# A change to a kernel

A Trainium2 kernel in raw Bass. Each change is traced through the code before it is run; then its result is given, and at the end why.

## The inputs

From the reference program:

~~~python
D_MODEL = 2048
BATCH = 1
SEQ = 256
DEPTH = 2
N_A = (DEPTH + 1) // 2
N_B = DEPTH - N_A
D_RNN = D_MODEL
LRU_BLOCK = 256
N_BLK = D_RNN // LRU_BLOCK
CONV_W = 4
LRU_C = 8.0
N_HEADS = D_MODEL // 128
NOPE_D = 128
ROPE_D = 64
QK_D = NOPE_D + ROPE_D
V_D = 128
Q_LORA = 512
KV_LORA = 512
ROPE_THETA = 10000.0
Q_BLOCK = 128
D_FF = ((8 * D_MODEL // 3 + 255) // 256) * 256
NORM_EPS = 1e-6
kernel_name = "yoco_rglru_mla_hybrid"
_drawn_inputs = setup_inputs
def setup_inputs(seed: int = 0) -> dict:
    key = jax.random.key(seed)
    ks = jax.random.split(key, 32)
    f32 = jnp.float32
    def w(k, shape, fan_in):
        return jax.random.normal(k, shape, f32) * (fan_in ** -0.5)
    def gain(k, shape):
        return 1.0 + 0.02 * jax.random.normal(k, shape, f32)
    def bias(k, shape):
        return 0.02 * jax.random.normal(k, shape, f32)
    x = jax.random.normal(ks[0], (BATCH, SEQ, D_MODEL), f32)
    offset = jax.random.randint(ks[1], (BATCH, 1), 0, 1024, dtype=jnp.int32)
    positions = offset + jnp.arange(SEQ, dtype=jnp.int32)[None, :]
    u = jax.random.uniform(ks[2], (N_A, D_RNN), f32, minval=0.9, maxval=0.999)
    a0 = u ** (1.0 / LRU_C)
    lru_lambda = jnp.log(a0) - jnp.log1p(-a0)
    return {
        "x": x,
        "positions": positions,
        "norm_mix": gain(ks[3], (DEPTH, D_MODEL)),
        "norm_ffn": gain(ks[4], (DEPTH, D_MODEL)),
        "lru_w_in": w(ks[5], (N_A, D_MODEL, 2 * D_RNN), D_MODEL),
        "lru_b_in": bias(ks[6], (N_A, 2 * D_RNN)),
        "lru_conv_w": w(ks[7], (N_A, CONV_W, D_RNN), CONV_W),
        "lru_conv_b": bias(ks[8], (N_A, D_RNN)),
        "lru_w_gate": w(ks[9], (N_A, N_BLK, LRU_BLOCK, 2 * LRU_BLOCK), LRU_BLOCK),
        "lru_b_gate": bias(ks[10], (N_A, N_BLK, 2 * LRU_BLOCK)),
        "lru_lambda": lru_lambda,
        "lru_w_out": w(ks[11], (N_A, D_RNN, D_MODEL), D_RNN),
        "lru_b_out": bias(ks[12], (N_A, D_MODEL)),
        "kv_norm_in": gain(ks[13], (D_MODEL,)),
        "w_dkv": w(ks[14], (D_MODEL, KV_LORA + ROPE_D), D_MODEL),
        "kv_latent_norm": gain(ks[15], (KV_LORA,)),
        "w_ukv": w(ks[16], (KV_LORA, N_HEADS, NOPE_D + V_D), KV_LORA),
        "k_norm": gain(ks[17], (QK_D,)),
        "w_dq": w(ks[18], (N_B, D_MODEL, Q_LORA), D_MODEL),
        "q_latent_norm": gain(ks[19], (N_B, Q_LORA)),
        "w_uq": w(ks[20], (N_B, Q_LORA, N_HEADS, QK_D), Q_LORA),
        "q_norm": gain(ks[21], (N_B, QK_D)),
        "w_o": w(ks[22], (N_B, N_HEADS * V_D, D_MODEL), N_HEADS * V_D),
        "ffn_w_in": w(ks[23], (DEPTH, D_MODEL, 2 * D_FF), D_MODEL),
        "ffn_w_out": w(ks[24], (DEPTH, D_FF, D_MODEL), D_FF),
    }
def setup_inputs(seed=0):
    import zlib
    import numpy as np
    out = dict(_drawn_inputs(seed))
    spreads = {}
    factors = {'norm_mix': 4.633,
     'norm_ffn': 2.833,
     'lru_b_gate': 8.0,
     'kv_norm_in': 8.0,
     'kv_latent_norm': 8.0,
     'k_norm': 8.0,
     'q_latent_norm': 8.0,
     'q_norm': 8.0,
     'lru_b_out': 2.974}
    for name, (base, spread) in spreads.items():
        noise = np.random.default_rng([zlib.crc32(name.encode()), seed]).standard_normal(out[name].shape)
        drawn = base * np.exp(spread * noise) if base else spread * noise
        out[name] = __import__('jax').numpy.asarray(drawn.astype(out[name].dtype))
    for name, factor in factors.items():
        out[name] = (out[name] * factor).astype(out[name].dtype)
    return out
~~~

## The kernel

This version passes the check below. Parts that the changes do not touch are left out, as marked.

~~~python
from contextlib import ExitStack
import numpy as np
import concourse.bass as bass
from concourse import mybir
F32 = mybir.dt.float32
F32R = mybir.dt.float32r
I32 = mybir.dt.int32
ALU = mybir.AluOpType
ACT = mybir.ActivationFunctionType
AX = mybir.AxisListType
P = 128
SEQ = 256
NT = SEQ // P
D = 2048
KT = D // P
FF = 5632
W = 512
KC = 4
FB = FF // W
# ... lines 20 to 32 left out
C_LOUT = C_GEL + 16
C_UP0 = C_LOUT + 16
# ... lines 35 to 38 left out
C_WO = C_PAIR + 2 * PAIRS
C_UP1 = C_WO + 16
C_DOWN1 = C_UP1 + 8 * FB
CHUNKS = C_DOWN1 + 4 * FB
DOWN_C = (C_LOUT, C_DOWN0, C_WO, C_DOWN1)
DOWN_G = (4, 2 * FB, 4, 2 * FB)
DOWN_G0 = (0, 4, 4 + 2 * FB, 8 + 2 * FB)
HI0 = {"x": 0, "lru": 16, 0: 80, 1: 96, "mix": 112, 2: 128}
LO0 = {"x": 0, 0: 16, 1: 32, "mix": 48, 2: 64}
G_MIX0, G_FFN0, G_KV, G_MIX1, G_FFN1, G_CKV, G_CQ, G_KN, G_QN = 0, 16, 32, 48, 64, 80, 84, 88, 89
ROWS_A = 90
B_IN, CONV_W, CONV_B = 0, 32, 96
# ... lines 51 to 67 stand in the diff
    return 4 * g if g < 2 else 8 + 4 * (g % 2)
TWO_PI = (6.28125, float(np.floor((2 * np.pi - 6.28125) * 2 ** 20) / 2 ** 20))
TWO_PI += (float(2 * np.pi - sum(TWO_PI)),)
PI_DOWN = 3.1415925
def build_program(nc, a, out):
    x, positions = a["x"], a["positions"]
    ctx = ExitStack()
    with ctx:
        def sb(name, shape, dt=F32, stack=ctx):
            return stack.enter_context(nc.sbuf_tensor(name, shape, dt))
        def sem(name):
            return ctx.enter_context(nc.semaphore(name))
        h = sb("h", [P, NT, D])
        act = sb("act", [P, KT, 2, SEQ], F32R)
        act_hi, act_lo = (act[:, :, part, :] for part in range(2))
        with nc.sbuf_tensor("raw", [P, 4, KC, W], F32) as raw_t:
            pass
        raw_lo_t = sb("raw_lo", [P, 4, KC, W], F32R)
        w_hi_t = sb("w_hi", [P, 4, KC, W], F32R)
        with nc.sbuf_tensor("t_raw", [P, LO_TILES, W], F32) as t_raw:
            pass
        w_lo_t = sb("w_lo", [P, LO_TILES, W], F32R)
# ... lines 90 to 97 stand in the diff
        utmp = sb("utmp", [P, 4, 260])
        ident = sb("ident", [P, P])
        mask = sb("mask", [P, 3 * P])
# ... lines 101 to 113 left out
        with nc.sbuf_tensor("feat", [P, 4 * FB, SEQ], F32) as feat:
# ... lines 115 to 133 left out
        with ExitStack() as over:
            sb("feat_0_19", [P, 20, SEQ], F32, over)
            bout = sb("bout", [P, D], F32, over)
            rows = sb("rows", [P, 3, P], F32, over)
            sp = sb("sp", [P, 6, KT], F32, over)
            diag = sb("diag", [P, NT, P], F32, over)
# ... lines 140 to 147 stand in the diff
        cq = flat[:, 5 * SEQ:5 * SEQ + NT * Q_LORA].rearrange("p (t d) -> p t d", t=NT)
        gate_in = [gtmp[:, t, :].rearrange("p (a b) -> p a b", a=2) for t in range(NT)]
        gate_in += [utmp[:, 2 * t:2 * t + 2, 0:SEQ] for t in range(NT)]
# ... lines 151 to 155 left out
        SS_X, SS_D, SS_T, RS = 0, 2, 10, 12
# ... lines 157 to 161 left out
        w0_in = [sem(f"w0_in{kk}") for kk in range(KC - 1)]
# ... lines 163 to 170 left out
        w_hi_done = sem("w_hi_done")
        w_lo_done = sem("w_lo_done")
        chunk_used = sem("chunk_used")
# ... lines 174 to 194 left out
        rstd_done = sem("rstd_done")
        ms_done = sem("ms_done")
# ... lines 197 to 231 left out
        side_copied = sem("side_copied")
# ... lines 233 to 237 left out
        g_sum = sem("g_sum")
        g_sum_hi = sem("g_sum_hi")
# ... lines 240 to 245 stand in the diff
        p1_done = sem("p1_done")
        u_step = sem("u_step")
        u_done = sem("u_done")
        c_gate = sem("c_gate")
# ... lines 250 to 309 left out
        def _(sp_):
# ... lines 311 to 390 left out
        def col(row_tile, c):
            return cols[:, row_tile, c:c + 1]
        def stat(c, n=1):
            return stats[:, c:c + n]
        gain = {"x": G_MIX0, 0: G_FFN0, 1: G_KV, "mix": G_MIX1, 2: G_FFN1}
        def hT_bank(kind, b, q):
            return ps[((4, 5), (6, 7), (0, 2), (1, 3))[b][q // 2] if kind == 1 else 2 * b + q // 2]
        def hT_psum(kind, b, q):
            return hT_bank(kind, b, q)[:, (q % 2) * SEQ:(q % 2 + 1) * SEQ]
# ... lines 400 to 419 left out
        def gate_block_done(eng, n):
            if n % 2:
                eng.wait_ge(chunk_used, C_GATE + n // 2 + 1)
            else:
                eng.wait_ge(gate_half, n // 2 + 1)
        def source_ready(eng, d, g):
            if d == 0:
                eng.wait_ge(y_done, g + 1)
            elif d == 2:
                eng.wait_ge(o_done, 2 * g + 2)
            else:
                eng.wait_ge(gT_act, g % FB + (FB * (d // 2) + 1))
        def chunk_size(n):
            if C_DKV <= n < C_DQ:
                return 2 * DKV
# ... lines 435 to 451 stand in the diff
            banks = banks_of((half + d) % 2 == 1)[0]
            return banks if d % 2 else [banks[n] for n in (0, 2, 1, 3)]
# ... lines 454 to 458 left out
        def _(act):
            A = nc.scalar
            def split(m, s, of_pair=False):
# ... lines 462 to 465 left out
                if not (isinstance(m, int) and m == 0):
                    act.wait_ge(chunk_used, 4 * m + s - 3)
                A.activation(flat_chunk(w_hi, s, size), flat_chunk(raw, s, size), ACT.Copy).then_inc(w_hi_done, 1)
            def act_tiles(kind, b):
                if kind != "x":
                    act.wait_ge(hT_mm, kind * NB + b + 1)
                for q in range(4):
                    k = 4 * b + q
                    if kind == "x":
# ... lines 475 to 484 stand in the diff
                                     ACT.Copy).then_inc(hT_copied, 1)
            def squares(d, b):
# ... lines 487 to 493 left out
            def stationary(d, g, slot):
                source_ready(act, d, g)
                if d in (1, 3):
                    act.wait_ge(chunk_used, DOWN_C[d] + (2 * g - 2 if g >= 4 else 2 * g - 6))
                elif d == 2:
                    act.wait_ge(chunk_used, C_PAIR if g < 2 else DOWN_C[d] - (g == 2))
                else:
                    act.wait_ge(chunk_used, DOWN_C[d] - 3 + g)
                A.activation(act_hi[:, slot:slot + 4, :], feat[:, 4 * (g % FB):4 * (g % FB) + 4, :],
                             ACT.Copy).then_inc(st_hi, 1)
# ... lines 504 to 509 left out
            def split_sums(m, s, q, e, tiles=UP_TILES, g_no=None):
                b21, b12 = tiles[1], tiles[2]
                first = slice(0, b21 + 1, b21)
                act.wait_ge(chunk_used, 4 * m + s - 3)
                if g_no is not None:
                    act.wait_ge(g_sum, g_no + 1)
                    j = g_no % (2 * len(DOWN_SUMS)) % 3
                    A.activation(s_hi[:, j, :, :], s_raw[:, j, :, :], ACT.Copy).then_inc(g_sum_hi, 1)
                act.wait_ge(raw_in[s], 16 * m + 16)
                A.activation(w_hi[s][:, first, :], raw[s][:, first, :], ACT.Copy)
                A.activation(w_hi[s][:, 3, :], raw[s][:, 3, :], ACT.Copy)
                act.wait_ge(t_sum, 3 * q + 1)
                A.activation(sum_hi_tiles(e)[:, 0:2, :], sum_tiles(t_raw, e)[:, 0:2, :], ACT.Copy).then_inc(sum_hi, 1)
                act.wait_ge(t_sum, 3 * q + 2)
                A.activation(w_hi[s][:, b12, :], raw[s][:, b12, :], ACT.Copy).then_inc(sum_hi, 1)
                act.wait_ge(t_sum, 3 * q + 3)
                A.activation(sum_hi_tiles(e)[:, 2, :], sum_tiles(t_raw, e)[:, 2, :], ACT.Copy).then_inc(w_hi_done, 1)
# ... lines 527 to 535 left out
            def two_pass(f):
                d = 2 * f + 1
                c0 = DOWN_C[d]
                def p1_out(n, half):
                    act.wait_ge(chunk_used, c0 + n + 1)
                    act.wait_ge(h_shared, 2 * f + half)
                    A.activation(gtmp[:, 0, :], banks_of(half == 0)[1][0][:, :], ACT.Copy).then_inc(p1_done, 1)
# ... lines 543 to 579 left out
                        squares(d, 1)
                    split((DOWN_C[d] + n + 4) // 4, n % 4)
                into_next(d, DOWN_C[d] + KT)
# ... lines 583 to 598 stand in the diff
                        if u in (3, 4) and isinstance(i, int) and i == FB - 1:
                            stationary(d + 1, u - 3, act_slot(u - 3))
# ... lines 601 to 614 stand in the diff
                    if u == 3:
                        act.wait_ge(side_done, f + 1)
                        A.activation(s_hi, side, ACT.Copy).then_inc(side_hi, 1)
                    if u == 7:
                        act.wait_ge(chunk_used, c0 + 8)
                        act.wait_ge(rstd_done, d + 1)
# ... lines 621 to 632 stand in the diff
                act.wait_ge(w0_in[kk] if kk < KC - 1 else raw_in[0], 16)
                A.activation(w_hi[0][:, kk, :], raw[0][:, kk, :],
                             ACT.Copy).then_inc(w_hi_done if kk == KC - 1 else w0_hi, 1)
            def first_tile(k):
                act.wait_ge(xT_mm, k + 1)
                A.activation(act_hi[:, k, :], xT_psum(0, k), ACT.Copy,
                             scale=col(0, gain["x"] + k)).then_inc(act_hi_done, 1)
            def half_split(s, half):
                act.wait_ge(raw_in[s] if half else half_in[s], 16)
                two = slice(2 * half, 2 * half + 2)
                A.activation(w_hi[s][:, two, :], raw[s][:, two, :],
                             ACT.Copy).then_inc(w_hi_done if half else half_hi, 1)
# ... lines 645 to 660 left out
            def rec_hi_block(n):
# ... lines 662 to 666 left out
                A.activation(rec_split[:, n % 4, 0, :, :], feat[:, 2 * n:2 * n + 2, :], ACT.Copy).then_inc(rec_hi, 1)
            for n in range(C_REC, C_GATE):
                j = n // 4
                if n == 5:
                    act.wait_ge(lam_done, 1)
                    A.activation(sp[:, 1, :], sp[:, 0, :], ACT.Exp, scale=-1.0).then_inc(lam_exp, 1)
# ... lines 673 to 696 left out
            def decay_tiles(k0):
# ... lines 698 to 703 left out
                for k in range(k0, k0 + 4):
                    A.activation(feat[:, 32 + k % 8, :], feat[:, 16 + k, :], ACT.Exp,
                                 scale=decay[:, 0, k:k + 1]).then_inc(a_done, 1)
# ... lines 707 to 710 left out
                for k in range(k0, k0 + 4):
                    A.activation(feat[:, 16 + k, :], feat[:, 16 + k, :], ACT.Tanh,
                                 scale=decay[:, 1, k:k + 1]).then_inc(tanh_done, 1)
# ... lines 714 to 743 left out
            for j in range(8):
# ... lines 745 to 750 left out
                for k in (2 * j, 2 * j + 1):
                    A.activation(act_hi[:, k, :], feat[:, k, :], ACT.Copy,
                                 scale=col(0, G_MIX1 + k)).then_inc(act_hi_done, 1)
                if j == 7:
                    act.wait_ge(rstd_done, 2)
                    act.wait_ge(act_lo_done, LO0["mix"] + 16)
                    for t in range(NT):
                        for hf in range(2):
                            A.activation(ckr[:, t, hf * HALF:(hf + 1) * HALF], ps[4 + 2 * hf + t][:, 0:HALF], ACT.Copy,
                                         scale=stat(RS + 4 + t)).then_inc(ckr_done, 1)
# ... lines 761 to 769 left out
            def latent_hi(i, g0):
                act.wait_ge(cT_mm, i + 1)
                for q in range(LT):
                    A.activation(act_hi[:, 4 * i + q, :], latent_psum(i, q), ACT.Copy,
                                 scale=col(0, g0 + q)).then_inc(c_hi, 1)
# ... lines 775 to 786 left out
            def pair(m, u, live=True, mid=True, old=True, first=False, group=None):
# ... lines 788 to 813 left out
                if mid:
                    act.wait_ge(t_mm, p)
                    A.activation(knT[:, :, :].rearrange("p e s -> p (e s)"), ps[4][:, :], ACT.Copy, scale=col(0, G_KN))
                    A.activation(qnT[:, :, :].rearrange("p e s -> p (e s)"), ps[5][:, :], ACT.Copy,
                                 scale=col(0, G_QN)).then_inc(t_act, 1)
# ... lines 819 to 829 left out
                if old:
                    act.wait_ge(o_mm, p - 1)
                    A.activation(feat[:, bass.ds(2 * p - 4, 2), :], ps[7][:, :].rearrange("p (e s) -> p e s", e=2),
                                 ACT.Copy).then_inc(o_done, 1)
# ... lines 834 to 852 left out
        def _(dve):
            V = nc.vector
            def split(m, s, of_pair=False, to=w_lo):
# ... lines 856 to 858 left out
                dve.wait_ge(w_hi_done, 4 * m + s + 1)
                V.tensor_tensor(flat_chunk(to, s, size), flat_chunk(raw, s, size),
                                flat_chunk(w_hi, s, size).bitcast(F32), ALU.subtract).then_inc(w_lo_done, 1)
            def lo_tile(k, src, g):
                return V.scalar_tensor_tensor(out=act_lo[:, k, :], in0=src, scalar=g,
                                              in1=act_hi[:, k, :].bitcast(F32), op0=ALU.mult, op1=ALU.subtract)
            def act_tiles(kind, b):
                for q in range(4):
                    k = 4 * b + q
                    if kind == "x":
                        dve.wait_ge(act_hi_done, k + 1)
                    elif q % 2 == 0:
# ... lines 871 to 891 stand in the diff
                V.tensor_tensor(t4, b12, b21, ALU.add).then_inc(t_sum, 1)
            def split_sums(m, s, q, e):
                dve.wait_ge(sum_hi, 2 * q + 1)
                V.tensor_tensor(sum_tiles(w_lo_t, e)[:, 0:2, :], sum_tiles(t_raw, e)[:, 0:2, :],
                                sum_hi_tiles(e)[:, 0:2, :].bitcast(F32), ALU.subtract)
                dve.wait_ge(sum_hi, 2 * q + 2)
                dve.wait_ge(t_sum, 3 * q + 3)
                V.tensor_tensor(flat_chunk(raw_lo, s, KC * W), flat_chunk(raw, s, KC * W),
                                flat_chunk(w_hi, s, KC * W).bitcast(F32), ALU.subtract)
                dve.wait_ge(w_hi_done, 4 * m + s + 1)
                V.tensor_tensor(sum_tiles(w_lo_t, e)[:, 2, :], sum_tiles(t_raw, e)[:, 2, :],
                                sum_hi_tiles(e)[:, 2, :].bitcast(F32), ALU.subtract).then_inc(w_lo_done, 1)
            def shared_add(shared, n_p1, n_done):
                n = 2 * n_p1
                dve.wait_ge(p1_done, n_p1 + 1)
                V.tensor_tensor(mix[:, 0, :], gtmp[:, 0, :], shared[2][:, :], ALU.add).then_inc(u_step, 1)
                dve.wait_ge(u_step, n + 1)
                V.tensor_tensor(gtmp[:, 1, :], mix[:, 0, :], shared[3][:, :], ALU.add).then_inc(u_step, 1)
                dve.wait_ge(u_step, n + 2)
                V.tensor_tensor(mix[:, 1, :], gtmp[:, 1, :], shared[1][:, :], ALU.add)
                V.tensor_tensor(mix[:, 0, :], mix[:, 0, :], shared[1][:, :], ALU.add).then_inc(u_done, 1)
                dve.wait_ge(u_done, n_done + 1)
            def down_sums(f, n):
                d, g_no = 2 * f + 1, down_sum_no(n)
                v, o, j = n % PASS_UNITS, 2 * len(DOWN_SUMS) * f + g_no, g_no % 3
                m, s = (DOWN_C[d] + n) // 4, n % 4
                dve.wait_ge(gT_act, FB * f + v // 2 + 1)
                dve.wait_ge(chunk_used, 4 * m + s - 3)
                a11, a21 = feat[:, 2 * v, 0:P], feat[:, 2 * v, P:SEQ]
                a12, a22 = feat[:, 2 * v + 1, 0:P], feat[:, 2 * v + 1, P:SEQ]
                V.tensor_tensor(s_raw[:, j, 0, :], a22, a21, ALU.subtract).then_inc(g_sum_step, 1)
                V.tensor_tensor(s_raw[:, j, 2, :], a11, a21, ALU.subtract)
                dve.wait_ge(g_sum_step, 2 * o + 1)
                V.scalar_tensor_tensor(out=s_raw[:, j, 1, :], in0=s_raw[:, j, 0, :], scalar=-1.0, in1=a11,
                                       op0=ALU.mult, op1=ALU.subtract).then_inc(g_sum_step, 1)
                dve.wait_ge(g_sum_step, 2 * o + 2)
                V.tensor_tensor(s_raw[:, j, 3, :], a12, s_raw[:, j, 1, :], ALU.add).then_inc(g_sum, 1)
                sums(m, s, down_unit_no(f, n), g_no % 2, DOWN_TILES)
# ... lines 930 to 942 left out
            def results_to_h(d, half, units):
                result = pass_banks(d, half)
# ... lines 945 to 983 left out
            def two_pass(f):
# ... lines 985 to 996 left out
                for n in range(DOWN_UNITS - 4):
# ... lines 998 to 1006 left out
                    if n + 4 < DOWN_UNITS and down_sum(n + 4):
                        down_sums(f, n + 4)
# ... lines 1009 to 1012 left out
                    into_next(d, DOWN_C[d] + DOWN_UNITS, PASS_UNITS)
            def up(f, c0, d):
# ... lines 1015 to 1029 stand in the diff
                    dve.wait_ge(chunk_used, 8 * i + (c0 + 8))
                    for t in range(NT):
                        V.tensor_tensor(gtmp[:, t, :], gtmp[:, t, :], result[2 * t][:, :], ALU.add).then_inc(c_gate, 1)
                    for t in range(NT):
                        k = V.tensor_tensor(mix[:, t, :], result[2 * t + 1][:, :], mix[:, t, :], ALU.subtract)
                    k.then_inc(r_done, 1)
                    dve.wait_ge(r_done, i + S_BLOCKS * f)
                    dve.wait_ge(silu_done, i + (FB * f + 1))
# ... lines 1038 to 1066 stand in the diff
                        V.tensor_tensor(side[:, :, 2, :], a11, a21, ALU.subtract).then_inc(u_done, 1)
                        dve.wait_ge(u_side, 2 * f + 1)
                        V.scalar_tensor_tensor(out=side[:, :, 1, :], in0=side[:, :, 0, :], scalar=-1.0, in1=a11,
                                               op0=ALU.mult, op1=ALU.subtract).then_inc(u_side, 1)
                        dve.wait_ge(u_side, 2 * f + 2)
                        V.tensor_tensor(side[:, :, 3, :], a12, side[:, :, 1, :], ALU.add).then_inc(side_done, 1)
                    if u == 4:
# ... lines 1074 to 1093 stand in the diff
                ins.then_inc(prep, 1)
                dve.wait_ge(prep, n_prep[0])
# ... lines 1096 to 1106 left out
            def columns(n, r, c0, c1, bank):
                dve.wait_ge(cols_mm, n)
                V.tensor_copy(cols[:, r, c0:c1], bank[:, c0:c1]).then_inc(cols_done, 1)
            def first_split(kk):
                if kk < KC - 1:
                    dve.wait_ge(w0_hi, kk + 1)
                else:
                    dve.wait_ge(w_hi_done, 1)
                V.tensor_tensor(w_lo[0][:, kk, :], raw[0][:, kk, :], w_hi[0][:, kk, :].bitcast(F32),
                                ALU.subtract).then_inc(w_lo_done if kk == KC - 1 else w0_lo, 1)
            def first_tile(k):
                dve.wait_ge(act_hi_done, k + 1)
                lo_tile(k, xT_psum(0, k), col(0, gain["x"] + k)).then_inc(act_lo_done, 1)
            def half_split(s, half):
                if half:
                    dve.wait_ge(w_hi_done, s + 1)
# ... lines 1123 to 1125 left out
                V.tensor_tensor(w_lo[s][:, two, :], raw[s][:, two, :], w_hi[s][:, two, :].bitcast(F32),
                                ALU.subtract).then_inc(w_lo_done if half else half_lo, 1)
# ... lines 1128 to 1421 left out
        def _(pool):
            G = nc.gpsimd
# ... lines 1424 to 1441 left out
            def rstd(ss, rs, n, width, signal):
                step(G.tensor_scalar(stat(rs, n), stat(ss, n), 1.0 / width, EPS, ALU.mult, ALU.add))
                G.tensor_tensor(stat(rs, n), stat(rs, n), minus_half[:, 0:n], ALU.pow).then_inc(signal, 1)
            pool.wait_ge(w_lo_done, 2)
# ... lines 1446 to 1450 left out
            pool.dma_start(bout[:, :], a["lru_b_out"][0:1, :].broadcast_to([P, D])).then_inc(bout_in, 16)
            pool.wait_ge(bout_in, 16)
            for t in range(NT):
                i = G.tensor_tensor(h[:, t, :], h[:, t, :], bout[:, :], ALU.add)
            i.then_inc(bout_added, 1)
            pool.wait_ge(sin_done, 1)
            for kind in range(2):
                for t in range(NT):
                    for half in range(2):
                        cut = slice(32 * half, 32 * half + 32)
                        other = slice(32 - 32 * half, 64 - 32 * half)
                        G.tensor_tensor(rope_c[:, kind, t, cut], ang[:, 7, t, :], rope_g[:, kind, cut], ALU.mult)
# ... lines 1463 to 1471 stand in the diff
            step(G.memset(qrT[0:ROPE, 1, :], 0.0))
            G.memset(stat(POOL_SLOT), 0.0).then_inc(qz_done, 1)
            pool.wait_ge(c_sq, 1)
            rstd(SS_C, RS_C, 2, KV_LORA, c_rstd)
            for t in range(NT):
                for e in range(2):
                    step(G.tensor_scalar(stat(SS_KR4 + 2 * t + e), stat(SS_KR + t), 1.0, QK * EPS, ALU.mult, ALU.add))
            pool.wait_ge(cq_sq, 2)
            rstd(SS_Q, RS_Q, 2, Q_LORA, c_rstd)
            with pool.Fori(0, PAIRS) as p:
                for n, (ss_ready, ss, more, rs, signal) in enumerate((
                        (k_ss, SS_K, SS_KR4, RS_K, k_rs), (q_ss, SS_QH, QK_EPS4, RS_QH, q_rs))):
                    pool.wait_ge(ss_ready, p + 1)
                    G.tensor_tensor(stat(rs, 4), stat(ss, 4), stat(more, 4), ALU.add).then_inc(pair_step, 1)
                    pool.wait_ge(pair_step, 4 * p + (2 * n + 1))
                    G.tensor_tensor(stat(rs, 4), stat(rs, 4), stat(INV_QK4, 4), ALU.mult).then_inc(pair_step, 1)
                    pool.wait_ge(pair_step, 4 * p + (2 * n + 2))
# ... lines 1489 to 1494 stand in the diff
            def products(outs, k, t_of, s, kk, c0, width, first, last):
                for t in range(NT):
                    hi, lo = (buf[:, k, t * P:(t + 1) * P] for buf in (act_hi, act_lo))
                    passes = ((hi, w_hi), (hi, w_lo), (lo, w_hi))
                    for n, (x_part, w_part) in enumerate(passes):
                        wp = t_of(w_part, s, kk)[:, c0:c0 + width]
                        i = T.matmul(outs[t], x_part, wp, start=first and n == 0, stop=last and n == 2)
                return i
            def chunk_rows(buf, s, kk):
                return buf[s][:, kk, :]
            def chunk(m, s, outs, k0, first, last, width=W, rows_of=chunk_rows, between=None, at=2, low_parts=0):
                pe.wait_ge(w_lo_done, 4 * m + s + 1)
# ... lines 1507 to 1512 left out
                i.then_inc(chunk_used, 1)
# ... lines 1514 to 1521 left out
            def transpose_g(n, banks):
                pe.wait_ge(g_done, n)
                for q in range(4):
                    for t in range(NT):
                        i = T.transpose(banks[q // 2][:, (q % 2) * SEQ + t * P:(q % 2) * SEQ + (t + 1) * P],
                                        gtmp[:, t, q * P:(q + 1) * P], ident[:, :])
                i.then_inc(gT_mm, 1)
# ... lines 1529 to 1534 left out
            def plain_unit(s, k0, result, first, last, ks=(0, 1), tiles=UP_TILES, lo=raw_lo, halves=(0, 1)):
                for kk in ks:
                    for t in range(NT):
                        for half in halves:
                            w = tuple(buf[s][:, tiles[2 * half + kk], :] for buf in (w_hi, lo))
                            i = product(result[2 * t + half], x_tile(k0 + kk, t), w, first and kk == 0,
                                        last and kk == 1)
                return i
# ... lines 1543 to 1551 left out
            def sum_unit(s, e, j, k0, result, shared, first, last, gT_needed, tiles=UP_TILES):
                own = [tuple(buf[s][:, n, :] for buf in (w_hi, raw_lo)) for n in tiles]
                t1, t3, t4 = ((sum_hi_tiles(e)[:, n, :], sum_tiles(w_lo_t, e)[:, n, :]) for n in range(3))
                s1, s2, s3, s4 = ((s_hi[:, j, r, :], s_lo[:, j, r, :]) for r in range(4))
                b11, b21, t2, b22 = own
                product(result[0], x_tile(k0 + 1, 0), b21, False, False)
                product(result[2], x_tile(k0 + 1, 1), t4, False, False)
                product(result[1], s4, b22, False, False)
                product(shared[2], s2, t2, first, last)
                product(shared[3], s3, t3, first, last)
                if first:
                    pe.wait_ge(gT_act, gT_needed)
# ... lines 1564 to 1583 stand in the diff
                        e.then_inc(chunk_used, 1)
                for u in range(8):
                    pe.wait_ge(act_lo_done, LO0[d] + max(8, 2 * u + 2))
                    pe.wait_ge(w_lo_done, c0 + u + 1)
# ... lines 1588 to 1596 stand in the diff
                for n in units:
                    if half == 0:
                        pe.wait_ge(w_lo_done, DOWN_C[d] + n + 1)
                    i = plain_unit(n, tile_of(d, 0, n), pass_banks(d, 0), n == 0, False, tiles=DOWN_TILES, lo=w_lo, halves=(half,))
                    if half:
                        i.then_inc(chunk_used, 1)
            def projection_unit(d, n, between=None):
                half, v = divmod(n, KT // 2)
                s, k0, result = n % 4, tile_of(d, half, v), pass_banks(d, half)
# ... lines 1606 to 1612 left out
                pe.wait_ge(w_lo_done, DOWN_C[d] + n + 1)
# ... lines 1614 to 1624 left out
                i.then_inc(chunk_used, 1)
# ... lines 1626 to 1628 left out
            def two_pass(f):
                d = 2 * f + 1
                for n in range(DOWN_UNITS):
                    half, v = divmod(n, PASS_UNITS)
                    result, shared = banks_of(half == 0)
                    s, k0 = n % 4, act_slot(n // 2) + 2 * (n % 2)
                    if v == 0:
                        pe.wait_ge(u_done, (FB + 2) * f + FB + half)
# ... lines 1637 to 1868 left out
def kernel(**inputs):
# ... lines 1870 to 1880 left out
    result = run_bass_kernel_spmd(nc, [feeds], core_ids=[0])
    return result.results[0]["out"]
~~~

## The check

Each version is built for the chip and then run in the instruction-level simulator with its race detector on. The run must end, and the outputs must be finite and agree with the reference within bounds. A version can fail by a data race, a semaphore race, a deadlock, NaN or inf, wrong values, a read of memory that it has not written, or a refusal by the build. The simulator fills memory that was never written with NaN and refuses most reads of bytes that still belong to an earlier tile.

## Change 1, to the kernel above

~~~diff
--- before.py
+++ after.py
@@ -51,17 +51,24 @@
 ROWS_B = 112
 B_GATE, LAM = 0, 32
 ROWS_C = 48
-LO_TILES = 18
 LO_AT = (0, 10, 6, 14)
 SIDE_AT = 12
-S_UNITS = (2, 4, 6)
+UP_SUMS = ((2, 4, 6), (2, 3, 5, 6))
+UP_PLACE = ({2: 1, 4: 0, 6: 1}, {2: 0, 3: 1, 5: 0, 6: 1})
+SIDE_UNITS = (2, 3, 4, 5, 6)
+SIDES = len(SIDE_UNITS)
+LO_TILES = SIDE_AT + 2 * SIDES
+FIRST_SUM, LAST_SUM = 2, 6
 S_BLOCKS = FB - 1
 PASS_UNITS = 2 * FB
 DOWN_UNITS = 2 * PASS_UNITS
 DOWN_SUMS = (2, 5, 7, 10, 12, 15, 17)
 UP_TILES, DOWN_TILES = (0, 1, 2, 3), (0, 2, 1, 3)
 SUM_BLOCKS = S_BLOCKS + 2
-SUMS = len(S_UNITS) * S_BLOCKS + 2 * len(DOWN_SUMS)
+POOL_UNITS = 2 * (FB - 2)
+TWO_BLOCKS = len(UP_SUMS[0]) + len(UP_SUMS[1])
+UP_TOTAL = TWO_BLOCKS * S_BLOCKS // 2
+SUMS = UP_TOTAL + 2 * len(DOWN_SUMS)
 def wo_slot(g):
     return (4 * g + 8) % KT
 def act_slot(g):
@@ -90,8 +97,8 @@
         raw, raw_lo, w_hi = ([t[:, s, :, :] for s in range(4)] for t in (raw_t, raw_lo_t, w_hi_t))
         w_lo = [w_lo_t[:, LO_AT[s]:LO_AT[s] + KC, :] for s in range(4)]
         def side_tiles(t, r):
-            return t[:, SIDE_AT + 3 * r:SIDE_AT + 3 * r + 3, :].rearrange("p a n -> p (a n)").rearrange(
-                "p (j r c) -> p j r c", j=3, r=4)
+            return t[:, SIDE_AT + SIDES * r:SIDE_AT + SIDES * (r + 1), :].rearrange("p a n -> p (a n)").rearrange(
+                "p (j r c) -> p j r c", j=SIDES, r=4)
         s_hi, s_lo = side_tiles(w_lo_t, 0), side_tiles(w_lo_t, 1)
         s_raw = side_tiles(t_raw, 1)
         gtmp = sb("gtmp", [P, NT, W])
@@ -140,8 +147,9 @@
             ones = sb("ones", [P, P], F32, over)
         feat = sb("feat_all", [P, 4 * FB, SEQ])
         flat = feat[:, :, :].rearrange("p a b -> p (a b)")
-        side_a = feat[:, 32:38, :].rearrange("p (j k) s -> p j k s", j=3)
-        side = feat[:, 38:44, :].rearrange("p a s -> p (a s)").rearrange("p (j r c) -> p j r c", j=3, r=4)
+        side_a = feat[:, 44 - 4 * SIDES:44 - 2 * SIDES, :].rearrange("p (j k) s -> p j k s", j=SIDES)
+        side = feat[:, 44 - 2 * SIDES:44, :].rearrange("p a s -> p (a s)").rearrange(
+            "p (j r c) -> p j r c", j=SIDES, r=4)
         mix = utmp[:, :, :].rearrange("p a b -> p (a b)")[:, 0:2 * W].rearrange("p (t w) -> p t w", t=NT)
         xn = flat[:, 0:NT * D].rearrange("p (t d) -> p t d", t=NT)
         ckr = flat[:, 0:NT * DKV].rearrange("p (t d) -> p t d", t=NT)
@@ -240,6 +248,7 @@
         g_sum_lo = sem("g_sum_lo")
         bank_done = sem("bank_done")
         h_shared = sem("h_shared")
+        pool_lo = sem("pool_lo")
         out_ready = sem("out_ready")
         t_sum = sem("t_sum")
         sum_hi = sem("sum_hi")
@@ -435,17 +444,27 @@
             return KC * 2 * QK if C_PAIR <= n < C_WO and n % 2 else KC * W
         def flat_chunk(buf, s, size):
             return buf[s].rearrange("p k n -> p (k n)")[:, 0:size]
-        def is_sum(i, u):
-            return u in S_UNITS and not (isinstance(i, int) and i in (0, FB))
-        def unit_no(f, i, u):
-            return 3 * i + (SUMS * f - 3 + S_UNITS.index(u))
+        def block_after(at):
+            return (0, 0) if at is None else (at[0], 1) if at[1] == 0 else (at[0] + 1, 0)
+        def place_user(par, u):
+            same = [v for v in UP_SUMS[par] if u - 4 < v < u and UP_PLACE[par][v] == UP_PLACE[par][u]]
+            return same[-1] if same else None
+        def is_sum(at, u):
+            return at is not None and u in UP_SUMS[at[1]]
+        def unit_no(f, at, u):
+            j, par = at
+            return TWO_BLOCKS * j + (SUMS * f + par * len(UP_SUMS[0]) + UP_SUMS[par].index(u))
+        def odd_tiles(buf, s):
+            return buf[s][:, 1:KC:2, :]
+        def pool_lo_needed(f, i, u):
+            return 2 * i + (POOL_UNITS * f + u - 3)
         def down_sum(n):
             return n % PASS_UNITS in DOWN_SUMS
         def down_sum_no(n):
             half, v = divmod(n, PASS_UNITS)
             return len(DOWN_SUMS) * half + DOWN_SUMS.index(v)
         def down_unit_no(f, n):
-            return SUMS * f + 3 * S_BLOCKS + down_sum_no(n)
+            return SUMS * f + UP_TOTAL + down_sum_no(n)
         def banks_of(odd):
             return (ps[4:8], ps[0:4]) if odd else (ps[0:4], ps[4:8])
         def pass_banks(d, half):
@@ -475,10 +494,10 @@
                         act.wait_ge(xT_mm, k + 1)
                     A.activation(act_hi[:, k, :], xT_psum(b, q) if kind == "x" else hT_psum(kind, b, q), ACT.Copy,
                                  scale=col(0, gain[kind] + k)).then_inc(act_hi_done, 1)
-                    if kind in (0, 2) and b and q == 1:
+                    if kind in (0, 2) and q % 2 and k // 2 in SIDE_UNITS:
                         for n in range(2):
-                            i = A.activation(side_a[:, b - 1, n, :], hT_psum(kind, b, n), ACT.Copy,
-                                             scale=col(0, gain[kind] + 4 * b + n))
+                            i = A.activation(side_a[:, SIDE_UNITS.index(k // 2), n, :], hT_psum(kind, b, q - 1 + n),
+                                             ACT.Copy, scale=col(0, gain[kind] + k - 1 + n))
                         i.then_inc(side_copied, 1)
                     if kind == 1 and q % 2:
                         A.activation(feat[:, k - 1:k + 1, :].rearrange("p a b -> p (a b)"), hT_bank(1, b, q)[:, :],
@@ -583,16 +602,19 @@
             def up(f, c0, d):
                 def silu(t, src):
                     return A.activation(gtmp[:, t, :], src, ACT.Silu, scale=stat(RS + 2 * (d + 1) + t))
-                def following(i, u):
-                    i, u = i + u // 4, (u + 4) % 8
+                def following(i, at, u):
+                    if u >= 4:
+                        i, at = i + 1, block_after(at)
+                    u = (u + 4) % 8
                     if isinstance(i, int) and i == FB:
                         down_split(f, u)
-                    elif is_sum(i, u):
-                        split_sums(2 * i + ((c0 + u) // 4), u % 4, unit_no(f, i, u), u % 4 // 2)
+                    elif is_sum(at, u):
+                        split_sums(2 * i + ((c0 + u) // 4), u % 4, unit_no(f, at, u), UP_PLACE[at[1]][u])
                     else:
                         split(2 * i + ((c0 + u) // 4), u % 4)
-                def body(i, odd):
-                    result, shared = banks_of(odd)
+                def body(j, par):
+                    i, at = 2 * j + (1 + par), (j, par)
+                    result, shared = banks_of(par == 0)
                     for u in range(8):
                         if u == 0:
                             gT_out(i - 1, i + FB * f, shared[0:2])
@@ -601,14 +623,14 @@
                         if u == 6:
                             act.wait_ge(chunk_used, 8 * i + (c0 + 7))
                             A.activation(gtmp[:, 0, :], shared[0][:, :], ACT.Copy).then_inc(p1_done, 1)
-                            following(i, 5)
+                            following(i, at, 5)
                         if u == 7:
                             for t in range(NT):
                                 act.wait_ge(c_gate, 2 * i + (2 * S_BLOCKS * f - 1 + t))
                                 k = silu(t, gtmp[:, t, :])
                             k.then_inc(silu_done, 1)
                         if u != 5:
-                            following(i, u)
+                            following(i, at, u)
                 for u in range(8):
                     if u == 1:
                         act_tiles(d, 3)
@@ -621,12 +643,12 @@
                         for t in range(NT):
                             k = silu(t, ps[2 * t][:, :])
                         k.then_inc(silu_done, 1)
-                    following(0, u)
+                    following(0, None, u)
                 with act.Fori(0, S_BLOCKS // 2 - 1) as j:
-                    body(2 * j + 1, True)
-                    body(2 * j + 2, False)
-                body(FB - 2, True)
-                body(FB - 1, False)
+                    body(j, 0)
+                    body(j, 1)
+                body(S_BLOCKS // 2 - 1, 0)
+                body(S_BLOCKS // 2 - 1, 1)
             dst, src = vec_loads[0]
             act.dma_start(dst, src, allow_slow_non_contiguous=True).then_inc(vec_in, 16)
             def first_split(kk):
@@ -871,21 +893,24 @@
                         dve.wait_ge(act_hi_done, HI0[kind] + k + 2)
                         if kind == 1:
                             dve.wait_ge(hT_copied, k // 2 + 1)
-                        elif b and q == 0:
-                            dve.wait_ge(side_copied, 3 * (kind // 2) + b)
+                        elif k // 2 in SIDE_UNITS:
+                            dve.wait_ge(side_copied, SIDES * (kind // 2) + SIDE_UNITS.index(k // 2) + 1)
                     lo_tile(k, xT_psum(b, q) if kind == "x" else hT_psum(kind, b, q),
                             col(0, gain[kind] + k)).then_inc(act_lo_done, 1)
             def stationary(g, slot, n):
                 dve.wait_ge(st_hi, n)
                 V.tensor_tensor(act_lo[:, slot:slot + 4, :], feat[:, 4 * (g % FB):4 * (g % FB) + 4, :],
                                 act_hi[:, slot:slot + 4, :].bitcast(F32), ALU.subtract).then_inc(st_lo, 1)
-            def sums(m, s, q, e, tiles=UP_TILES):
-                b11, b21, b12, b22 = (raw[s][:, n, :] for n in tiles)
+            def sums(m, s, q, e, tiles=UP_TILES, behind=None):
+                _, b21, b12, b22 = (raw[s][:, n, :] for n in tiles)
                 dve.wait_ge(raw_in[s], 16 * m + 16)
                 dve.wait_ge(chunk_used, 4 * m + s - 3)
+                if behind is not None:
+                    dve.wait_ge(chunk_used, behind)
                 t13, t4 = sum_tiles(t_raw, e)[:, 0:2, :], sum_tiles(t_raw, e)[:, 2, :]
-                V.tensor_tensor(t13[:, 0, :], b11, b12, ALU.add)
-                V.tensor_tensor(t13[:, 1, :], b12, b22, ALU.add).then_inc(t_sum, 1)
+                first = raw[s][:, tiles[0]:tiles[2] + 1:tiles[2] - tiles[0], :]
+                second = raw[s][:, tiles[2]:tiles[3] + 1:tiles[3] - tiles[2], :]
+                V.tensor_tensor(t13, first, second, ALU.add).then_inc(t_sum, 1)
                 dve.wait_ge(t_sum, 3 * q + 1)
                 V.tensor_tensor(b12, t13[:, 0, :], b22, ALU.add).then_inc(t_sum, 1)
                 dve.wait_ge(t_sum, 3 * q + 2)
@@ -1015,15 +1040,23 @@
                 def gated(t, src):
                     return V.scalar_tensor_tensor(out=gtmp[:, t, :], in0=src, scalar=stat(RS + 2 * (d + 1) + t),
                                                   in1=gtmp[:, t, :], op0=ALU.mult, op1=ALU.mult)
-                def following(i, u):
-                    i, u = i + u // 4, (u + 4) % 8
+                def following(i, at, u):
+                    if u >= 4:
+                        i, at = i + 1, block_after(at)
+                    u = (u + 4) % 8
                     m, s = 2 * i + ((c0 + u) // 4), u % 4
                     if isinstance(i, int) and i == FB:
                         down_split(f, u)
-                    elif is_sum(i, u):
-                        if u != S_UNITS[0]:
-                            sums(m, s, unit_no(f, i, u), s // 2)
-                        split_sums(m, s, unit_no(f, i, u), s // 2)
+                    elif u < 2 and not (isinstance(i, int) and i == 1):
+                        dve.wait_ge(w_hi_done, 4 * m + s + 1)
+                        V.tensor_tensor(raw_lo[s][:, 0:KC:2, :], raw[s][:, 0:KC:2, :],
+                                        w_hi[s][:, 0:KC:2, :].bitcast(F32), ALU.subtract).then_inc(w_lo_done, 1)
+                    elif is_sum(at, u):
+                        if u != FIRST_SUM:
+                            before = place_user(at[1], u)
+                            sums(m, s, unit_no(f, at, u), UP_PLACE[at[1]][u],
+                                 behind=None if before is None else 8 * i + (c0 + before + 1))
+                        split_sums(m, s, unit_no(f, at, u), UP_PLACE[at[1]][u])
                     else:
                         split(m, s, to=raw_lo)
                 def result_out(i, result):
@@ -1038,29 +1071,32 @@
                     for t in range(NT):
                         k = gated(t, mix[:, t, :])
                     k.then_inc(g_done, 1)
-                def body(i, odd):
-                    result, shared = banks_of(odd)
+                def body(j, par):
+                    i, at = 2 * j + (1 + par), (j, par)
+                    result, shared = banks_of(par == 0)
                     for u in range(8):
                         if u in (3, 4) and isinstance(i, int) and i == FB - 1:
                             stationary(u - 3, act_slot(u - 3), DOWN_G0[d + 1] + u - 2)
                         if u == 6:
                             shared_add(shared, i + (SUM_BLOCKS * f - 1), i + (FB + 2) * f)
-                            following(i, 5)
+                            following(i, at, 5)
                             if isinstance(i, int) and i == FB - 1:
-                                down_sums(f, S_UNITS[0])
+                                down_sums(f, DOWN_SUMS[0])
                             else:
-                                sums(2 * i + (c0 // 4 + 2), 2, unit_no(f, i + 1, 2), 1)
+                                after = block_after(at)
+                                sums(2 * i + (c0 // 4 + 2), 2, unit_no(f, after, FIRST_SUM),
+                                     UP_PLACE[after[1]][FIRST_SUM])
                             continue
                         if u == 7:
                             result_out(i, result)
-                            following(i, 6)
+                            following(i, at, 6)
                         if u != 5:
-                            following(i, u)
+                            following(i, at, u)
                 for u in range(8):
                     if u == 1:
                         act_tiles(d, 3)
                     if u == 2:
-                        dve.wait_ge(side_copied, 3 * f + 3)
+                        dve.wait_ge(side_copied, SIDES * (f + 1))
                         a11, a21 = side_a[:, :, 0, 0:P], side_a[:, :, 0, P:SEQ]
                         a12, a22 = side_a[:, :, 1, 0:P], side_a[:, :, 1, P:SEQ]
                         V.tensor_tensor(side[:, :, 0, :], a22, a21, ALU.subtract).then_inc(u_side, 1)
@@ -1074,20 +1110,20 @@
                         dve.wait_ge(side_hi, f + 1)
                         V.tensor_tensor(s_lo, side, s_hi.bitcast(F32), ALU.subtract).then_inc(side_lo, 1)
                     if u == 6:
-                        sums(c0 // 4 + 2, 2, unit_no(f, 1, 2), 1)
+                        sums(c0 // 4 + 2, 2, unit_no(f, (0, 0), FIRST_SUM), UP_PLACE[0][FIRST_SUM])
                         continue
                     if u == 7:
                         dve.wait_ge(chunk_used, c0 + 8)
                         dve.wait_ge(silu_done, FB * f + 1)
                         gated(0, ps[1][:, :])
                         gated(1, ps[3][:, :]).then_inc(g_done, 1)
-                        following(0, 6)
-                    following(0, u)
+                        following(0, None, 6)
+                    following(0, None, u)
                 with dve.Fori(0, S_BLOCKS // 2 - 1) as j:
-                    body(2 * j + 1, True)
-                    body(2 * j + 2, False)
-                body(FB - 2, True)
-                body(FB - 1, False)
+                    body(j, 0)
+                    body(j, 1)
+                body(S_BLOCKS // 2 - 1, 0)
+                body(S_BLOCKS // 2 - 1, 1)
             n_prep = [0]
             def step(ins):
                 n_prep[0] += 1
@@ -1463,9 +1499,21 @@
                         i = G.tensor_tensor(rope_s[:, kind, t, cut], ang[:, 6 - half, t, :], rope_g[:, kind, other],
                                             ALU.mult)
             i.then_inc(rope_done, 1)
-            for d in (0, 1):
-                pool.wait_ge(ms_done, d + 1)
-                rstd(SS_T, RS + 2 * (d + 1), 2, D, rstd_done)
+            def low_halves(f, c0):
+                with pool.Fori(1, FB - 1) as i:
+                    for u in range(2):
+                        pool.wait_ge(w_hi_done, 8 * i + (c0 + 8 + u + 1))
+                        if u == 0:
+                            pool.wait_ge(p1_done, i + SUM_BLOCKS * f)
+                        else:
+                            pool.wait_ge(c_gate, 2 * i + (2 * S_BLOCKS * f - 1))
+                        G.tensor_tensor(odd_tiles(raw_lo, u), odd_tiles(raw, u), odd_tiles(w_hi, u).bitcast(F32),
+                                        ALU.subtract).then_inc(pool_lo, 1)
+            pool.wait_ge(ms_done, 1)
+            rstd(SS_T, RS + 2, 2, D, rstd_done)
+            low_halves(0, C_UP0)
+            pool.wait_ge(ms_done, 2)
+            rstd(SS_T, RS + 4, 2, D, rstd_done)
             pool.wait_ge(st_lo, DOWN_G0[2])
             pool.wait_ge(rstd_done, 2)
             step(G.memset(qrT[ROPE:P, 0, :], 0.0))
@@ -1489,6 +1537,7 @@
                     G.tensor_tensor(stat(rs, 4), stat(rs, 4), minus_half[:, 0:4], ALU.pow).then_inc(signal, 1)
             pool.wait_ge(ms_done, 3)
             rstd(SS_T, RS + 6, 2, D, rstd_done)
+            low_halves(1, C_UP1)
         @block.tensor
         def _(pe):
             T = nc.tensor
@@ -1564,20 +1613,24 @@
                 product(shared[0], x_tile(k0, 0), b11, first, last)
                 return product(shared[1], s1, t1, first, last)
             def up(f, c0, d):
-                def body(i, odd):
-                    result, shared = banks_of(odd)
+                def body(j, par):
+                    i, at = 2 * j + (1 + par), (j, par)
+                    result, shared = banks_of(par == 0)
                     for u in range(8):
                         if u == 0:
                             pe.wait_ge(u_done, i + (FB + 2) * f)
-                        if u == S_UNITS[0]:
+                        if u == FIRST_SUM:
                             pe.wait_ge(side_lo, f + 1)
                         pe.wait_ge(w_lo_done, 8 * i + (c0 + u + 1))
-                        if u in S_UNITS:
-                            e = sum_unit(u % 4, u % 4 // 2, S_UNITS.index(u), 2 * u, result, shared,
-                                         u == S_UNITS[0], u == S_UNITS[-1], i + FB * f)
-                        elif u == 1:
-                            plain_unit(u, 2 * u, result, False, False, (0,))
-                            transpose_g(i + FB * f, shared[0:2])
+                        if u in UP_SUMS[par]:
+                            e = sum_unit(u % 4, UP_PLACE[par][u], SIDE_UNITS.index(u), 2 * u, result, shared,
+                                         u == FIRST_SUM, u == LAST_SUM, i + FB * f)
+                        elif u < 2:
+                            plain_unit(u, 2 * u, result, u == 0, False, (0,))
+                            if u == 1:
+                                transpose_g(i + FB * f, shared[0:2])
+                            if not (isinstance(i, int) and i == 1):
+                                pe.wait_ge(pool_lo, pool_lo_needed(f, i, u))
                             e = plain_unit(u, 2 * u, result, False, False, (1,))
                         else:
                             e = plain_unit(u % 4, 2 * u, result, u == 0, u == 7)
@@ -1588,9 +1641,11 @@
                     plain_unit(u % 4, 2 * u, ps[0:4], u == 0, u == 7).then_inc(chunk_used, 1)
                     if u < 2:
                         transpose_h(d, 2 + u)
-                with pe.Fori(0, S_BLOCKS // 2) as j:
-                    body(2 * j + 1, True)
-                    body(2 * j + 2, False)
+                body(0, 0)
+                body(0, 1)
+                with pe.Fori(1, S_BLOCKS // 2) as j:
+                    body(j, 0)
+                    body(j, 1)
             def tile_of(d, half, v):
                 return (2 * v + 8) % KT if d == 2 and half == 0 else 2 * v
             def half_units(d, half, units=(0, 1)):
~~~

### Trace

1. The diff, in order.
 - Constants: `UP_SUMS`, `UP_PLACE`, `SIDES` = 5, `LO_TILES` from 18 to 12+10 = 22; TWO_BLOCKS 7, UP_TOTAL 35, SUMS 49, POOL_UNITS 18.
 - `side_tiles` widens to 5 units; `side_a`/`side` move to feat 24:34 and 34:44.
 - New semaphore `pool_lo`; helpers for block and place.
 - ACT: side copies for units 2..6; `following`/`body` take (j, par).
 - DVE: `side_copied` counts; `sums` merges two adds and gains `behind`; even-tile subtraction for units 0 and 1.
 - Pool: `low_halves` subtracts the odd tiles.
 - PE: places from `UP_PLACE`, waits on `pool_lo`, first two blocks peeled.

2. Merged add in `sums`. For UP_TILES, `first` is 0:3:2 = tiles (0,2) and `second` is 2:4:1 = (2,3), giving b11+b12 and b12+b22. For DOWN_TILES (0,2,1,3), `first` is 0:2:1 = (0,1) and `second` is 1:4:2 = (1,3). These are again b11,b12 and b12,b22. Both match the removed lines.

3. Unit numbers. Block 1 is (0,0): units 2,4,6 get 0,1,2. Block 2 is (0,1): units 2,3,5,6 get 3..6. Block 3 starts at 7, and block 10, (4,1), ends at 28+3+3 = 34. Down sums start at 35. DVE issues unit 2 of the next block at step 6 and unit 3 at step 7; ACT follows 6, then 7. The `t_sum` and `sum_hi` sequences therefore keep unit order.

4. Can a sum place be overwritten while PE still reads it? In par 1, unit 5 takes place 0 from unit 2: `behind` is 8i+c0+3, which is unit 2 used. Unit 6 takes place 1 from unit 3: `behind` is 8i+c0+4. Unit 3 takes place 1 from unit 6 of the block before, and its ordinary slot wait covers unit 7 of that block. In par 0, unit 6 follows unit 2 by four, covered by the slot wait; unit 4 takes place 0 from the earlier block's unit 5, also covered.
 Down sum 2 takes place 0 after waiting for slot 2, unit 6 of block 10. The places are ordered.

5. Does `behind` block its own supplier? At step 1 of block i, DVE waits for unit 2 of block i. Unit 2's `w_lo_done` was raised at step 7 of block i-1, and unit 3's likewise. ACT's `gT_out` at step 0 needs PE's transposes in unit 1, which need `g_done` from the earlier block. PE reaches unit 2 without DVE's step 1, so no cycle forms.

6. Pool halves. In `plain_unit`, kk=0 uses tiles 0 and 2, and kk=1 uses 1 and 3. DVE converts 0:KC:2 and Pool 1:KC:2, disjoint. Pool trip i=1 serves block 2; PE needs 2·2+0-3 = 1 and then 2. At block 10 PE needs 17 and 18, which trip i=9 gives. For f=1 the offset is 18.
 Block 1 is the integer 1 in DVE's prologue, so DVE splits it whole, and peeled PE `body(0, 0)` omits the Pool wait. Pool waits for `w_hi_done` of the same unit, so raw and w_hi are ready. PE raises `chunk_used` only after `pool_lo`.
 The pacing waits `p1_done` (i+12f) and `c_gate` (2i+20f-1) concern block i, before PE needs block i+1. The operands are SBUF, which GpSimd may access.

7. Does Pool's later work get stuck behind `low_halves(0, C_UP0)`? `rstd` for `ms_done` 1 precedes it, and the second comes after its last trip, whose waits are for block 9 of the first up pass. `low_halves(1, C_UP1)` follows `ms_done` 3. Both positions match the program's phases.

8. Side copies. k = 5,7,9,11,13 give indices 0..4, reading tiles q-1 and q with gains k-1 and k. DVE waits for SIDES·(kind//2)+index+1 before reading the same PSUM bank; step 2 needs 5 or 10. Feat 24:34 is read at step 2, before block 1's `gT_out` begins filling from tile 0. `SIDE_UNITS.index(u)` on PE agrees, and unit 4 in par 1 is plain without harm.

9. `s_raw` aliases `s_lo`, now tiles 17..21. Down sum 2 writes j=0 only after unit 6 of block 10 is used, the last sum of that pass. Closed.

10. Space. `LO_TILES` grows by 4 tiles of 2048 bytes, 8192 bytes per partition. `raw`, `t_raw` and the `over` tensors are released and re-covered by `raw_lo`, `w_lo` and `feat_all`, so each pair counts once. The persistent printed tensors in bytes:
 - h: 2·2048·4 = 16384.
 - act: 16·2·256·4 = 32768; total 49152.
 - raw_lo: 4·4·512·4 = 32768; total 81920.
 - w_hi: 32768; total 114688.
 - w_lo: 22·512·4 = 45056; total 159744.
 - gtmp: 4096; total 163840.
 - utmp: 4·260·4 = 4160; total 168000.
 - ident: 512; mask: 1536; total 170048.
 - feat_all: 44·256·4 = 45056; total 215104.

11. Which limit applies? The Trainium skill's SBUF page gives 224 KiB active, less a 16 KiB descriptor scratch, about 208 KiB usable: 212992 bytes. The old total, with w_lo at 36864, was 206912, leaving 6080 bytes for the small tensors in lines 101 to 113. The new total exceeds the limit by 2112 bytes before those tensors count. Do any two of the nine share space? Each `sb(...)` without `over` enters `ctx`, which stays open to the end, so none is released.
 The lines that make the Bass object are left out; nothing printed reduces the scratch, and the kernel issues a Pool DMA (`bout`), which uses descriptor rings there.

12. Weighing. The schedule changes close: the riskiest access, Pool's in-place write of `raw_lo`, is held by `w_hi_done` before and `pool_lo` after. What remains is the allocation, met before any instruction runs: 215104 bytes plus small tensors against about 212992. The forecast is that the build refuses the kernel for lack of SBUF space, with the remaining doubt on a scratch reservation that the printed lines do not show.

Verdict before the run: the build refuses it (chance of passing: 39 in 100).

### Result

The version passed the check.

## Why change 1 passed

A near version failed with a data race:

~~~text
RaceCondition: Single-core race (core 0)
WRITE(t_raw) without proper synchronization with prior op READ(w_lo) which is PE instruction #2129, but this WRITE is only synchronized with PE instructions through #2109.
Prior Instruction I-8662 :  PE Matmult out=[dt.float32@bank5_set:[[512, 128], [1, 512]]] in=[dt.float32r@w_lo_set:[[11264, 128], [1, 512]], dt.float32r@w_lo_set+6144:[[11264, 128], [1, 128]]] start_tensor_calc=False stop_tensor_calc=False tile_size=(128, 128) tile_position=(0, 0) 
[cut]
~~~

From that version to this one:

~~~diff
--- before.py
+++ after.py
@@ -447,4 +447,7 @@
         def block_after(at):
             return (0, 0) if at is None else (at[0], 1) if at[1] == 0 else (at[0] + 1, 0)
+        def place_user(par, u):
+            same = [v for v in UP_SUMS[par] if u - 4 < v < u and UP_PLACE[par][v] == UP_PLACE[par][u]]
+            return same[-1] if same else None
         def is_sum(at, u):
             return at is not None and u in UP_SUMS[at[1]]
@@ -899,8 +902,10 @@
                 V.tensor_tensor(act_lo[:, slot:slot + 4, :], feat[:, 4 * (g % FB):4 * (g % FB) + 4, :],
                                 act_hi[:, slot:slot + 4, :].bitcast(F32), ALU.subtract).then_inc(st_lo, 1)
-            def sums(m, s, q, e, tiles=UP_TILES):
+            def sums(m, s, q, e, tiles=UP_TILES, behind=None):
                 _, b21, b12, b22 = (raw[s][:, n, :] for n in tiles)
                 dve.wait_ge(raw_in[s], 16 * m + 16)
                 dve.wait_ge(chunk_used, 4 * m + s - 3)
+                if behind is not None:
+                    dve.wait_ge(chunk_used, behind)
                 t13, t4 = sum_tiles(t_raw, e)[:, 0:2, :], sum_tiles(t_raw, e)[:, 2, :]
                 first = raw[s][:, tiles[0]:tiles[2] + 1:tiles[2] - tiles[0], :]
@@ -1049,5 +1054,7 @@
                     elif is_sum(at, u):
                         if u != FIRST_SUM:
-                            sums(m, s, unit_no(f, at, u), UP_PLACE[at[1]][u])
+                            before = place_user(at[1], u)
+                            sums(m, s, unit_no(f, at, u), UP_PLACE[at[1]][u],
+                                 behind=None if before is None else 8 * i + (c0 + before + 1))
                         split_sums(m, s, unit_no(f, at, u), UP_PLACE[at[1]][u])
                     else:
~~~

The place most at risk is the sum-tile place that units now share at three units' distance. In par 1, `UP_PLACE` is `{2: 0, 3: 1, 5: 0, 6: 1}`. The slot wait `dve.wait_ge(chunk_used, 4 * m + s - 3)` for unit 5 comes to 8i+c0+2 (c0 a multiple of 4), so only unit 1 is known to be used while unit 2 may still read place 0. `place_user(1, 5)` returns 2, and `behind` raises the wait to 8i+c0+3. Unit 6 waits likewise for unit 3, at 8i+c0+4.

The near version lacks `place_user` and `behind`. Its message names a WRITE of `t_raw`, which takes the bytes that `w_lo` later occupies, against a PE read of `w_lo`. That matmul reads offset 6144 = 12·512, the `s_hi` tile with j=0, so unit 2, and writes bank 5, which is `shared[1]` in par 1: the `s1`, `t1` product. The writing unit is not printed; unit 5's `sums` is likely.

In the kernel before the change no place returned after fewer than four units, so the slot wait sufficed. The deciding rule, that a rewrite must be ordered behind the last PE reader, comes from the message and the code.

On a chip. No chip run of this version is shown, and a pass in the simulator leaves that open.

The trace in hindsight. Step 4 closed the real hazard correctly; steps 11 and 12 went wrong. The 215104 bytes of step 10 recount correctly, and the message's row stride of 11264 = 22·512 fits the enlarged `w_lo`. Step 11 took the SBUF page's "≈208 KiB usable" as the builder's limit. The pass disagrees with that figure as a limit for this build: 215104 bytes fitted, and the active size of 224 KiB is 229376, leaving 14272. Whether a scratch is reserved, and how large, is not shown by the run.

Step 11 also gave the old version's 6080 spare bytes without counting the small tensors in lines 101 to 113, and so they test nothing. The printed code showed no reservation, as step 12 admitted, and no sum passed the active size.

Step 7 is loose: the last trip of `low_halves` also waits on `w_hi_done` for units 0 and 1 of block 10, through `8 * i + (c0 + 8 + u + 1)`. No cycle follows from it. Step 11 also speaks of nine tensors where step 10 lists ten; the sum itself includes all ten.

To carry over. When a change lets units share a buffer place at a shorter distance than the slot ring, compute for each unit which earlier reader the slot wait covers and look for a wait on the place's last user. A space total between the SBUF page's approximate usable size and its active size does not by itself establish a refusal.
